# Attention score stage on the Vector engine: bias add and row maximum joined in one reducing instruction, with the matching mask fill, semaphores and PSUM release

A Trainium2 kernel in raw Bass, reviewed for correctness before it was run.

## The reference

~~~python
import math
import jax, jax.numpy as jnp
from jax import lax
import numpy as np
D_MODEL = 1024
BATCH = 1
SEQ = 1024
DEPTH = 1
DEC_BATCH = 1
DEC_SEQ = 512
PAST_LEN = 128
EPS = 1e-6
HEAD_DIM = 64
ATTN_GROUPS = ((128, 1), (512, 4), (2048, 16))
N_GROUPS = 3
HEADS_PER_GROUP = D_MODEL // 128
N_ATTN_HEADS = N_GROUPS * HEADS_PER_GROUP
ATTN_QKV_WIDTH = N_ATTN_HEADS * HEAD_DIM
ATTN_WIDTH = HEADS_PER_GROUP * HEAD_DIM
HYENA_WIDTH = D_MODEL
HYENA_ORDER = 2
SHORT_CONV = 3
FILTER_EMB = 33
N_BANDS = (FILTER_EMB - 1) // 2
FILTER_HIDDEN = 64
DECAY_TARGET = 1e-2
FAST_DECAY_PCT = 0.3
SLOW_DECAY_PCT = 1.5
NUM_BUCKETS = 32
MAX_DISTANCE = 1024
NEG_INF = -1e30
IN_SIZES = (ATTN_QKV_WIDTH, ATTN_QKV_WIDTH, ATTN_QKV_WIDTH, ATTN_WIDTH, 3 * HYENA_WIDTH, HYENA_WIDTH, 2 * D_MODEL)
IN_WIDTH = 3 * ATTN_QKV_WIDTH + ATTN_WIDTH + 4 * HYENA_WIDTH + 2 * D_MODEL
kernel_name = 'hybrid_dilated_attn_hyena_encoder'
def _split_points():
    return [int(c) for c in np.cumsum(IN_SIZES)[:-1]]
def _rms_norm(x, g):
    xf = x.astype(jnp.float32)
    y = xf * lax.rsqrt(jnp.mean(xf * xf, axis=-1, keepdims=True) + EPS)
    return (y * g.astype(jnp.float32)).astype(x.dtype)
def _t5_bucket(rel):
    half = NUM_BUCKETS // 2
    max_exact = half // 2
    n = jnp.abs(rel)
    nf = jnp.maximum(n, 1).astype(jnp.float32)
    large = max_exact + (jnp.log(nf / max_exact) / math.log(MAX_DISTANCE / max_exact) * (half - max_exact)).astype(jnp.int32)
    large = jnp.minimum(large, half - 1)
    return jnp.where(rel > 0, half, 0) + jnp.where(n < max_exact, n, large)
def _dilated_window_attention(q, k, v, bias_table, window, dilation):
    b, s, h, hd = q.shape
    r = dilation
    blk = window // (2 * dilation)
    lr = s // r
    nb = -(-lr // blk)
    lp = nb * blk
    def to_sub(t):
        t = t.reshape(b, lr, r, h, hd).transpose(0, 2, 1, 3, 4)
        return jnp.pad(t, ((0, 0), (0, 0), (0, lp - lr), (0, 0), (0, 0)))
    def neighbours(t):
        t = jnp.pad(t, ((0, 0), (0, 0), (blk, blk), (0, 0), (0, 0))).reshape(b, r, nb + 2, blk, h, hd)
        return jnp.concatenate([t[:, :, :-2], t[:, :, 1:-1], t[:, :, 2:]], axis=3)
    qb = to_sub(q).reshape(b, r, nb, blk, h, hd).astype(jnp.float32)
    kb = neighbours(to_sub(k)).astype(jnp.float32)
    vb = neighbours(to_sub(v)).astype(jnp.float32)
    qi = jnp.arange(blk)[:, None]
    kj = jnp.arange(3 * blk)[None, :] - blk
    delta = kj - qi
    bias = bias_table.astype(jnp.float32)[_t5_bucket(delta * r)].transpose(2, 0, 1)
    key_sub = jnp.arange(nb)[:, None, None] * blk + kj[None]
    valid = (jnp.abs(delta) <= blk)[None] & (key_sub >= 0) & (key_sub < lr)
    logits = jnp.einsum('brnqhd,brnkhd->brnhqk', qb, kb) * (hd ** -0.5) + bias
    logits = jnp.where(valid[:, None], logits, NEG_INF)
    m = jnp.max(logits, axis=-1, keepdims=True)
    p = jnp.exp(logits - m)
    den = jnp.sum(p, axis=-1)
    o = jnp.einsum('brnhqk,brnkhd->brnqhd', p, vb) / jnp.swapaxes(den, -1, -2)[..., None]
    lse = m[..., 0] + jnp.log(den)
    o = o.reshape(b, r, lp, h, hd)[:, :, :lr].transpose(0, 2, 1, 3, 4).reshape(b, s, h, hd)
    lse = jnp.swapaxes(lse, -1, -2).reshape(b, r, lp, h)[:, :, :lr].transpose(0, 2, 1, 3).reshape(b, s, h)
    return o, lse
def _hyena_filters(length, w1, b1, w2, b2, w3, b3, w4, freq):
    f32 = jnp.float32
    t = jnp.linspace(0.0, 1.0, length, dtype=f32)[:, None]
    ang = (2.0 * math.pi / length) * jnp.arange(length, dtype=f32)[:, None]
    bands = jnp.linspace(1e-4, N_BANDS - 1, N_BANDS, dtype=f32)[None]
    z = jnp.concatenate([t, jnp.cos(ang * bands), -jnp.sin(ang * bands)], axis=-1)
    fr = freq.astype(f32)
    hdn = jnp.sin(fr * (z @ w1.astype(f32) + b1.astype(f32)))
    hdn = jnp.sin(fr * (hdn @ w2.astype(f32) + b2.astype(f32)))
    hdn = jnp.sin(fr * (hdn @ w3.astype(f32) + b3.astype(f32)))
    filt = hdn @ w4.astype(f32)
    max_decay = math.log(DECAY_TARGET) / FAST_DECAY_PCT
    min_decay = math.log(DECAY_TARGET) / SLOW_DECAY_PCT
    deltas = jnp.abs(jnp.linspace(min_decay, max_decay, HYENA_WIDTH, dtype=f32))
    decay = jnp.exp(-t * deltas[None])
    return filt.reshape(length, HYENA_ORDER, 2, HYENA_WIDTH) * decay[:, None, None]
def _long_conv(z, h_fwd, h_bwd, skip):
    length = z.shape[1]
    c = z.shape[-1]
    kcirc = jnp.concatenate([h_fwd, jnp.zeros((1, c), jnp.float32), h_bwd[:0:-1]], axis=0)
    zf = z.astype(jnp.float32)
    spec = jnp.fft.rfft(zf, n=2 * length, axis=1) * jnp.fft.rfft(kcirc, axis=0)[None]
    y = jnp.fft.irfft(spec, n=2 * length, axis=1)[:, :length]
    return y + zf * skip.astype(jnp.float32)
def _layer(x, rel_bias, pre_g, post_g, w_in, conv_w, conv_b, fw1, fb1, fw2, fb2, fw3, fb3, fw4, ffreq, skip, w_br_a, w_br_h, w_out):
    b, s, _ = x.shape
    f32 = jnp.float32
    hn = _rms_norm(x, pre_g)
    proj = jnp.einsum('bsd,de->bse', hn, w_in)
    q, k, v, gate_a, u_hy, gate_h, merge = jnp.split(proj, _split_points(), axis=-1)
    q = q.reshape(b, s, N_GROUPS, HEADS_PER_GROUP, HEAD_DIM)
    k = k.reshape(b, s, N_GROUPS, HEADS_PER_GROUP, HEAD_DIM)
    v = v.reshape(b, s, N_GROUPS, HEADS_PER_GROUP, HEAD_DIM)
    outs, lses = [], []
    for g, (window, dilation) in enumerate(ATTN_GROUPS):
        o_g, lse_g = _dilated_window_attention(q[:, :, g], k[:, :, g], v[:, :, g], rel_bias[:, g * HEADS_PER_GROUP:(g + 1) * HEADS_PER_GROUP], window, dilation)
        outs.append(o_g)
        lses.append(lse_g)
    wts = jax.nn.softmax(jnp.stack(lses), axis=0)
    attn = jnp.einsum('gbsh,gbshd->bshd', wts, jnp.stack(outs)).reshape(b, s, ATTN_WIDTH).astype(x.dtype)
    attn_branch = jnp.einsum('bse,ed->bsd', attn * jax.nn.silu(gate_a), w_br_a)
    up = jnp.pad(u_hy, ((0, 0), (1, 1), (0, 0)))
    u_c = up[:, :-2] * conv_w[0] + up[:, 1:-1] * conv_w[1] + up[:, 2:] * conv_w[2] + conv_b
    hv, hx1, hx2 = jnp.split(u_c, 3, axis=-1)
    filt = _hyena_filters(s, fw1, fb1, fw2, fb2, fw3, fb3, fw4, ffreq)
    zz = hx1.astype(f32) * _long_conv(hv, filt[:, 0, 0], filt[:, 0, 1], skip[0])
    zz = hx2.astype(f32) * _long_conv(zz, filt[:, 1, 0], filt[:, 1, 1], skip[1])
    hy = zz.astype(x.dtype)
    hy_branch = jnp.einsum('bse,ed->bsd', hy * jax.nn.silu(gate_h), w_br_h)
    g_a, g_h = jnp.split(merge, 2, axis=-1)
    merged = jax.nn.sigmoid(g_a) * attn_branch + jax.nn.sigmoid(g_h) * hy_branch
    out = jnp.einsum('bsd,de->bse', merged, w_out)
    return x + _rms_norm(out, post_g)
def setup_inputs(seed: int = 0) -> dict:
    key = jax.random.key(seed)
    ks = jax.random.split(key, 20)
    def nrm(k, shape, scale):
        return scale * jax.random.normal(k, shape, jnp.float32)
    D, L = D_MODEL, DEPTH
    return {
        'x_prompt': nrm(ks[0], (BATCH, SEQ, D), 1.0),
        'x_sample': nrm(ks[1], (DEC_BATCH, DEC_SEQ, D), 1.0),
        'rel_bias': nrm(ks[2], (NUM_BUCKETS, N_ATTN_HEADS), 0.2),
        'pre_norm_g': 1.0 + nrm(ks[3], (L, D), 0.1),
        'post_norm_g': 1.0 + nrm(ks[4], (L, D), 0.1),
        'w_in': nrm(ks[5], (L, D, IN_WIDTH), D ** -0.5),
        'conv_w': nrm(ks[6], (L, SHORT_CONV, 3 * HYENA_WIDTH), SHORT_CONV ** -0.5),
        'conv_b': nrm(ks[7], (L, 3 * HYENA_WIDTH), 0.02),
        'filt_w1': nrm(ks[8], (L, FILTER_EMB, FILTER_HIDDEN), FILTER_EMB ** -0.5),
        'filt_b1': nrm(ks[9], (L, FILTER_HIDDEN), 0.1),
        'filt_w2': nrm(ks[10], (L, FILTER_HIDDEN, FILTER_HIDDEN), FILTER_HIDDEN ** -0.5),
        'filt_b2': nrm(ks[11], (L, FILTER_HIDDEN), 0.1),
        'filt_w3': nrm(ks[12], (L, FILTER_HIDDEN, FILTER_HIDDEN), FILTER_HIDDEN ** -0.5),
        'filt_b3': nrm(ks[13], (L, FILTER_HIDDEN), 0.1),
        'filt_w4': nrm(ks[14], (L, FILTER_HIDDEN, HYENA_ORDER * 2 * HYENA_WIDTH), 0.05 * FILTER_HIDDEN ** -0.5),
        'filt_freq': 1.0 + nrm(ks[15], (L, FILTER_HIDDEN), 0.1),
        'hyena_skip': nrm(ks[16], (L, HYENA_ORDER, HYENA_WIDTH), 1.0),
        'w_branch_a': nrm(ks[17], (L, ATTN_WIDTH, D), ATTN_WIDTH ** -0.5),
        'w_branch_h': nrm(ks[18], (L, HYENA_WIDTH, D), HYENA_WIDTH ** -0.5),
        'w_out': nrm(ks[19], (L, D, D), D ** -0.5),
    }
def reference(x_prompt, x_sample, rel_bias, pre_norm_g, post_norm_g, w_in, conv_w, conv_b, filt_w1, filt_b1, filt_w2, filt_b2, filt_w3, filt_b3, filt_w4, filt_freq, hyena_skip, w_branch_a, w_branch_h, w_out):
    def run(x):
        for l in range(DEPTH):
            x = _layer(x, rel_bias, pre_norm_g[l], post_norm_g[l], w_in[l], conv_w[l], conv_b[l], filt_w1[l], filt_b1[l], filt_w2[l], filt_b2[l], filt_w3[l], filt_b3[l], filt_w4[l], filt_freq[l], hyena_skip[l], w_branch_a[l], w_branch_h[l], w_out[l])
        return x
    y_prompt = run(x_prompt)
    y_sample = run(x_sample)
    return (y_prompt, y_sample)
_drawn_inputs = setup_inputs
def setup_inputs(seed=0):
    import zlib
    import numpy as np
    out = dict(_drawn_inputs(seed))
    spreads = {}
    factors = {'rel_bias': 2.904}
    for name, (base, spread) in spreads.items():
        noise = np.random.default_rng([zlib.crc32(name.encode()), seed]).standard_normal(out[name].shape)
        drawn = base * np.exp(spread * noise) if base else spread * noise
        out[name] = __import__('jax').numpy.asarray(drawn.astype(out[name].dtype))
    for name, factor in factors.items():
        out[name] = (out[name] * factor).astype(out[name].dtype)
    return out
~~~

## The kernel before

This version passed the check below.

Parts that the change does not touch are left out, as marked.

~~~python
import itertools
import math
from contextlib import ExitStack
import numpy as np
import concourse.bass as bass
import concourse.mybir as mybir
ALU = mybir.AluOpType
ACT = mybir.ActivationFunctionType
AX = mybir.AxisListType
F32, FP16, I32 = mybir.dt.float32, mybir.dt.float16, mybir.dt.int32
P = 128
D = 1024
KD = D // P
SP, SS = 1024, 512
T = SP + SS
NT = T // P
BANK = 512
HD = 64
HEADS = 8
GROUPS = ((128, 1), (512, 4), (2048, 16))
QKV = len(GROUPS) * HEADS * HD
AW = HEADS * HD
HW = AW // 2
HH = HEADS // 2
WC = 256
BLK = 64
NEG = -1e30
NBUCK = 32
MAXDIST = 1024
FEMB, FHID = 33, 64
EPS = 1e-6
OFF_GA = 3 * QKV
OFF_U = OFF_GA + AW
OFF_GH = OFF_U + 3 * D
OFF_MG = OFF_GH + D
INW = OFF_MG + 2 * D
PADC = BLK
COL_P = PADC
COL_S = PADC + SP + PADC
HC = COL_S + SS + PADC
SPANS = (COL_P, COL_P + BANK, COL_S)
FQ = 256
NQ = D // FQ
RAD = 8
VPAIRS = 7
BW = 3 * P
BROW = 2 * 2 * P - 1
OW = HW + 2 * HH
# ... lines 49 to 55 left out
def stride(g, seq):
    return min(GROUPS[g][1], (SP, SS)[seq] // P)
def bias_tables():
    hot = np.zeros((NBUCK, 3 * BANK), np.float32)
    mask = np.zeros((HEADS, 3 * BANK), np.float32)
    for g, seq, col, reach in ((0, 0, 0, BROW // 2), (1, 0, 0, BROW // 2), (2, 0, 0, P - 1), (2, 1, 2 * P - 1, P - 1)):
        dilation, r = GROUPS[g][1], stride(g, seq)
        for i, apart in enumerate(range(-reach, reach + 1)):
            if apart * r % dilation == 0 and abs(apart * r) <= BLK * dilation:
                hot[bucket(np.array(apart * r)), g * BANK + col + i] = 1.0
            else:
                mask[:, g * BANK + col + i] = NEG
    return hot, mask
def filter_features(length):
# ... lines 70 to 79 left out
COMP_AT = {A2R: (0, 0), A2N: (0, 1), A0: (0, 2), A4: (0, 3), A1R: (1, 0), A3R: (1, 1), A1N: (1, 2), A3I: (1, 3)}
def dft(L, half):
# ... lines 82 to 117 left out
    units[0] += [(0, 0, addi(r), 0, 2 * w), (0, 1, addi(s), 0, 2 * w)]
    for k1, (ar, ai, negated) in enumerate(((A1R, A1N, True), (A2R, A2N, True), (A3R, A3I, False)), 1):
        for m in range(nc):
            ks = k1 + 8 * (np.arange(P) + m * P)
# ... lines 122 to 137 left out
TABS = (dft(SS, 0), dft(SS, 1))
LENS = (SP, SS)
# ... lines 140 to 142 left out
SIGNAL_TABS = used_tables(0, (0, 1), (0, 1)) + used_tables(1, (0, 1), (0, 1))
KERNEL_TABS = used_tables(0, (0, 2, 3), (0, 1)) + used_tables(1, (0, 1), (0, 1))
INVW = TABS[0]["inv"].shape[1]
# ... lines 146 to 149 left out
UC_W = SP + 1 + SS
# ... lines 151 to 175 left out
def value_tiles(g):
    if g == 0:
        return [(P * m, 1) for m in range(SP // P + 1)] + [(COL_S - PADC + P * m, 1) for m in range(SS // P + 1)]
    out = []
    for seq, c0, n in ((0, COL_P, SP), (1, COL_S, SS)):
        r = stride(g, seq)
        for m in range(n // P):
            out.append((c0 + m * P // (n // r) + r * (m * P % (n // r)), r))
    return out
def build(nc, ins, cst, y_p, y_s):
    dram = {}
    for name, shape in (("uc", [3 * KD, P, UC_W]), ("og", [3, T, 2, OW]), ("hy", [KD, P, T]),
                        ("hn", [P, KD * HC]), ("sums", [24, P, 4 * 2 * FQ]),
                            ("ks", [12, 2, P, 8 * 2 * FQ]), ("brow", [P, HEADS, 3 * BANK]), ("brow1", [HEADS, 3 * BANK])):
        dram[name] = nc.dram_tensor("s_" + name, shape, F32, kind="Internal")
# ... lines 191 to 193 left out
    with ExitStack() as ctx:
        def sem(name):
            return ctx.enter_context(nc.semaphore(name))
        ARENA = 53200
        mem = ctx.enter_context(nc.sbuf_tensor("mem", [P, ARENA], F32))
        ps = ctx.enter_context(nc.psum_tensor("ps", [P, 8, BANK], F32))
# ... lines 200 to 211 left out
        fcol = part(8)
        small = part(72)
        wsc = part(100)
        BASE = top[0]
        CW, CB, CG = 0, 9 * KD, 12 * KD
        NCOLS = 13 * KD
        ssq, rstd = small[:, 0:NT], small[:, NT:2 * NT]
        ssq2, rstd2 = small[:, 2 * NT:3 * NT], small[:, 3 * NT:4 * NT]
        H3_AT = ARENA - T // 2
        h3 = part(T // 2, H3_AT)
# ... lines 222 to 227 left out
        EARLY = top[0]
        NB_U, NB_A, NB_M = 3 * D // WC, 6 * 3, 22 + 4
        NB = NB_U + NB_A + NB_M
        descale = [wsc[:, b:b + 1] for b in range(NB)]
        amax, amax_all, wexp, wscale = ([wsc[:, NB + 3 * x + i:NB + 3 * x + i + 1] for i in range(3)] for x in range(4))
        XC = NB + 12
        gscaled = wsc[:, XC:XC + KD]
        gmax, gmax_all, xscale, xdescale = (wsc[:, XC + KD + i:XC + KD + i + 1] for i in range(4))
        SC = XC + KD + 4
# ... lines 237 to 255 left out
        FEAT_AT = top[0] - 2 * T - 3 * FHID - 6 * BANK
# ... lines 257 to 276 left out
        py = part(4 * FQ)
        stat = [cols[:, 2 * HH * i:2 * HH * i + 2 * HH] for i in range(6)]
        relb = small[:, 4 * NT:4 * NT + 3 * HEADS]
        assert top[0] <= ARENA
        def slab16(words):
# ... lines 282 to 287 left out
        ZC_AT = BASE + KD * HC + 2 * KD * WC
# ... lines 289 to 313 left out
        MERGED = top[0]
        mt = grid(KD, T)
        OUT = top[0]
# ... lines 317 to 328 left out
        GSC = MERGED + 12 * OW
# ... lines 330 to 335 left out
        osq = mem[:, OUT + 5 * D:OUT + 6 * D]
        mt_max = small[:, 4 * NT:4 * NT + KD * len(SPANS)]
        b_max = mt_max
        m_max, m_all_max, m_descale, m_scale = ([wsc[:, 3 * i + s:3 * i + s + 1] for s in range(3)] for i in range(4))
        o_descale, o_scale = [wsc[:, 12 + 4 * s:16 + 4 * s] for s in range(3)], wsc[:, 24:28]
        names = """ld_small ld_tabs ld_gain dve_steps ld_w0 ld_w1 w_amax w_all w_scale w_hi w_lo g_amax g_all
            root_seed g_scale rows_T cols_ok fcols_ok pads_ok n_sq n_mean n_root n_rstd n_scaled n_T n_evA n_evD
            hn_saved u_ready u_evac u_mid u_tap u_conv h_mm h_arg h_sin b_mm b_rows b_stored b_copied a_ready a_evac
            a_score a_biased a_max a_prob a_pT a_ptcopied a_ov a_oevac f_gen f_gen_used f_ge f_up f_pq f_maxed f_alled ld_bound ld_ke ld_ko ld_ftab16
            p_first p_hi p_lo f_r f_im f_y f_post
            ld_hx ld_ftab ld_itab g_cmb g_sc g_exp m_mul b_maxed b_alled b_scaled b_hi b_lo h_hi h_lo m_acc o_sq o_root o_r o_y""".split()
        S = {n: sem(n) for n in names}
# ... lines 348 to 363 left out
        NSP = len(SPANS)
        U_TILES = 3 * KD * NSP
        USEQ = [(0, 0), (1, 0), (0, 1), (1, 1), (0, 2), (1, 2)] + [(c, s) for c in range(2, 3 * KD) for s in range(NSP)]
        UPOS = {tile: n for n, tile in enumerate(USEQ)}
        NQK = 2 * 2 * NSP
        NVT = [len(value_tiles(H // 2)) // 2 for H in range(6)]
        def v_slot(H, i):
            return (sum(NVT[:H]) + i) % VPAIRS
        STEPS = NT * 2
        NSTEP = 6 * STEPS
        AHEAD = 6
# ... lines 375 to 385 left out
        FILL = [[(0, m) for m in range(NQK + 1)]] + [filler(H) for H in range(6)]
        TILES = [tile for group in FILL for tile in group]
        SEQ = {tile: n for n, tile in enumerate(TILES)}
# ... lines 389 to 397 left out
        MIX = [[FILL[H + 1][m] for m in shared(H, n, 1)] for H in range(6) for n in range(STEPS)]
        PARTS = [[FILL[H + 1][u // KD] + (u % KD,) for u in shared(H, n, KD)] for H in range(6) for n in range(STEPS)]
# ... lines 400 to 402 left out
        def ptile(H, m):
            kind = min(m // (2 * NSP), 2)
            return kind, m - 2 * NSP * kind, NB_U + 3 * H + kind
        ITEMS = [(0, q, o) for q0 in range(0, NQ, 2) for o in range(2) for q in (q0, q0 + 1)]
        ITEMS += [(1, q, o) for o in range(2) for q in range(NQ // 2)]
        NI = len(ITEMS)
        WIDE0 = ITEMS.index((1, 0, 0))
        NTILE = SP // P
# ... lines 411 to 423 left out
        FILTER_UNITS = 2 * K0_UNITS - 1
# ... lines 425 to 456 left out
        LAST = [(b, used[b] - 1) for b in range(8)]
        PR0 = [sum(8 if wide(x) else 4 for x in range(i)) for i in range(NI + 1)]
        UNITS = [(0, q, o, 0) for q in range(NQ) for o in range(2)]
        N_LONG = len(UNITS)
        UNITS += [(1, q, o, x) for q in range(NQ // 2) for o in range(2) for x in range(2)]
        N_SHORT = len(UNITS) - N_LONG
        SLOT0 = 8
        PAIRS = [(u, m) for u in range(len(UNITS)) for m in range(4 if u < N_LONG else 2)]
        NPAIR = len(PAIRS)
        SUM0 = [2 * min(u, N_LONG) + max(u - N_LONG, 0) for u in range(len(UNITS) + 1)]
        NSUM = SUM0[-1]
        def first_pair(u):
# ... lines 469 to 479 left out
        LOADS = {7: (("w", 0), ("d", 0), ("w", 1), ("w", 2), ("d", 2), ("d", 1)), 8: (("w", 3),), 9: (("w", 4), ("d", 3), ("d", 4)),
                 10: (("w", 5), ("d", 5), ("w", 6), ("d", 6)), 11: (("w", 7),), 12: (("w", 8), ("d", 7), ("d", 8), ("w", 9)),
                 13: (("w", 10), ("w", 11), ("d", 10)), 14: (("w", 12), ("d", 12), ("w", 13), ("w", 14), ("d", 14)), 15: (("w", 15),)}
        PIECES = []
# ... lines 484 to 488 left out
        NPIECE = len(PIECES)
        PRELUDE, PIECE0 = NQK + 1, 5
        DECAY_FIRST = [[decay_of(u) for u in range(len(UNITS))].index(d) for d in range(NQ + NQ // 2)]
        PIECE_END = [max(p for p in range(NPIECE) if PIECES[p][0] == i) + 1 for i in range(NI)]
# ... lines 493 to 513 left out
        M_BLOCKS = [(w_in, OFF_GA + WC * i) for i in range(2)]
# ... lines 515 to 528 left out
        MSEQ = [("ga", j, s) for s in range(2) for j in range(2)] + [("ga", j, 0) for j in (2, 3)]
        for x in range(NT):
            MSEQ += [("T", x, 0)] + others[x:x + 1]
        POS = {e: n for n, e in enumerate(MSEQ)}
        MT_A = len(MSEQ)
        MT_GH = MT_A + 2 * NSP + 2 * NSP * (KD - 2)
        MT_H = MT_GH + KD * NSP
        MT_O = MT_H + 2 * KD * NSP
# ... lines 537 to 542 left out
        HSEQ = [("m", 0, 0), ("m", 0, 1), ("m", 0, 2), ("w", 0, 0), ("w", 0, 1), ("m", 1, 0), ("w", 0, 2), ("m", 1, 1), ("m", 1, 2)]
        HSEQ += [("w", 1, s) for s in range(NSP)]
        HSEQ += [(kind, d, s) for d in range(2, KD) for kind in "mw" for s in range(NSP)]
        HPOS = {e: MT_H + n for n, e in enumerate(HSEQ)}
# ... lines 547 to 550 left out
        M_DONE = [POS["ga", 2 * i + 1, NSP - 1] + 1 for i in range(2)]
# ... lines 552 to 570 left out
        DS = [(d, s) for d in range(KD) for s in range(NSP)]
        GATES = [tile_ma(d, s) for d, s in DS] + list(range(MT_GH, MT_H)) + [tile_mh(d, s) for d, s in DS]
        BRANCH = [tile_wa(d, s) for d, s in DS] + [None] * (KD * NSP) + [tile_wh(d, s) for d, s in DS]
        N_A, N_H = KD * NSP, 2 * KD * NSP
        SPLITS = {6 * i: (4 + 2 * i, 5 + 2 * i) for i in range(1, 5)}
# ... lines 576 to 613 left out
        def w_max(dve, b):
            dve.wait_ge(ld_w(b), 16 * (b // 2 + 1))
            if b >= 3:
                dve.wait_ge(S["w_all"], b - 2)
            dve.tensor_reduce(amax[b % 3], raw_of(b).rearrange("p k c -> p (k c)"), AX.X,
                              ALU.max, apply_absolute_value=True).then_inc(S["w_amax"], 1)
        def w_allmax(pool, b):
            pool.wait_ge(S["w_amax"], b + 1)
            if b >= 3:
                pool.wait_ge(S["w_scale"], b - 2)
            pool.partition_all_reduce(amax_all[b % 3], amax[b % 3], P, bass.bass_isa.ReduceOp.max).then_inc(S["w_all"], 1)
        def w_place(b):
            return ring[b % 3] if b < NB_U + NB_A else mring[(b - NB_U - NB_A) % 4]
# ... lines 627 to 633 left out
        def power_of_two(dve, chain, settle, out, mx, low):
            chain(dve.tensor_scalar(out.bitcast(I32), mx.bitcast(I32), 0x7F800000, None, ALU.bitwise_and))
            settle()
            chain(dve.tensor_scalar(out, out, 2.0 ** -86, low, ALU.max, ALU.mult))
            settle()
        def w_power(dve, chain, settle, b):
# ... lines 640 to 656 left out
        PREPARED = NB_U + NB_A
        V_BLOCK = [NB_U + 3 * H + 2 for H in range(6)]
        SCALE, LOW, LARGEST = {}, {}, {}
        SCALE[0, 1], LOW[0, 2], LARGEST[0, 3] = V_BLOCK[0], V_BLOCK[0], V_BLOCK[0] + 1
        SCALE[FILL[0][-2]] = LOW[FILL[0][-1]] = V_BLOCK[0] + 1
        for H in range(5):
            group = FILL[H + 1]
            done = max(n for n, tile in enumerate(group) if tile[0] == H) + 1
            k, v = V_BLOCK[H] + 2, V_BLOCK[H] + 3
            LARGEST[group[1]] = k
# ... lines 667 to 671 left out
        LOW_SLOT = {LOW[tile]: n for n, tile in enumerate(FILL[0]) if tile in LOW}
# ... lines 673 to 681 left out
        def _(sp):
# ... lines 683 to 772 left out
            TAIL = PRELUDE + NSTEP - STEPS + 3
# ... lines 774 to 817 left out
            for i in range(NI):
# ... lines 819 to 823 left out
                if i >= 1:
                    sp.wait_ge(S["f_post"], 2 * i)
                c0, nch = chans(i)
                c0 += KD * (1 + o)
                sp.dma_start(planes(hx, i), uc_d[c0:c0 + nch, :, UC0[s]:UC0[s] + LENS[s]].rearrange("c p t -> p c t")
                             ).then_inc(S["ld_hx"], 16)
                if i + 1 < NI:
# ... lines 831 to 849 left out
        NSMALL, NTABS = 16 * 12, 16 * 7
        @block.gpsimd
        def _(pool):
# ... lines 853 to 858 left out
            pool.wait_ge(S["g_amax"], 1)
            pool.partition_all_reduce(gmax_all, gmax, P, bass.bass_isa.ReduceOp.max).then_inc(S["g_all"], 1)
            for b in range(3):
                w_allmax(pool, b)
# ... lines 863 to 881 left out
            for c in range(3 * KD):
# ... lines 883 to 886 left out
                if c == 5:
                    pool.wait_ge(S["f_maxed"], 2)
                    pool.partition_all_reduce(f_all_max, f_max, P, bass.bass_isa.ReduceOp.max).then_inc(S["f_alled"], 1)
                for x in range(NSP):
                    for n in early_pairs(c + 1, x):
# ... lines 892 to 906 left out
            def load_bias(H):
                g, h0 = H // 2, HH * (H % 2)
                if H >= 2:
                    pool.wait_ge(S["a_biased"], STEPS * (H - 1))
                if g < 2:
                    pool.dma_start(bwt[H % 2], skewed(g, P - 1, P, h0, BW)).then_inc(ld_bias[H % 2], 16)
# ... lines 913 to 980 left out
            def b_allmax(n):
                pool.wait_ge(S["b_maxed"], n + 1)
                pool.partition_all_reduce(b_all_max[n % 3], b_amax[n % 3], P, bass.bass_isa.ReduceOp.max).then_inc(S["b_alled"], 1)
            w_allmax(pool, M0 + 2)
            for t in range(2, NT):
# ... lines 986 to 1011 left out
            for s in range(NSP):
                pool.wait_ge(mt_maxed, s + 1)
                pool.partition_all_reduce(m_all_max[s], m_max[s], P, bass.bass_isa.ReduceOp.max).then_inc(mt_all, 1)
            for t in range(NT):
                pool.wait_ge(S["o_y"], t + 1)
# ... lines 1017 to 1021 left out
        def _(pe):
# ... lines 1023 to 1065 left out
            for g in range(3):
                mm = pe.matmul(ps[0:HEADS, g, :], relb[0:NBUCK, HEADS * g:HEADS * g + HEADS],
                               hot[0:NBUCK, BANK * g:BANK * g + BANK], start=True, stop=True)
            mm.then_inc(S["b_mm"], 1)
            def filter_layer(l):
# ... lines 1071 to 1075 left out
                if l == 2:
                    turns_ = hid[0:FHID, 0:SP].rearrange("p (m c h) -> p h m c", h=2, c=P)
                    tiles = hid[0:FHID, SP:T].rearrange("p (m h c) -> p h m c", h=2, c=P)
                    for h in range(2):
                        for s, c0, src in ((0, 0, turns_[:, h, 0:3, :]), (1, 0, turns_[:, h, 3:4, :]), (1, P, tiles[:, h, :, :])):
                            mm = pe.matmul(ps[FHID * h:FHID * h + FHID, s, c0:c0 + P * src.shape[1]], fw[0:FHID, FHID * l:FHID * l + FHID],
                                           src, start=True, stop=True)
                    mm.then_inc(S["h_mm"], 1)
                    return
                for s in range(3):
                    src = feat if l == 0 else hid
                    mm = pe.matmul(ps[0:FHID, s, :], fw[0:kk, FHID * l:FHID * l + FHID],
                                   src[0:kk, BANK * s:BANK * s + BANK], start=True, stop=True)
                mm.then_inc(S["h_mm"], 1)
            def early_pair(n):
# ... lines 1091 to 1098 left out
                for h in range(2):
                    r = slice(FHID * h, FHID * h + FHID)
                    pe.matmul(ps[:, 2 * (n % 2) + h, :], h3[r, c:c + P], early_w4[u % 3][r, :], start=True, stop=True
                              ).then_inc(S["f_gen"], 1)
            for c in range(2, 3 * KD):
# ... lines 1104 to 1131 left out
            def score_pair(n):
                N = 2 * n
                H, g, t, _ = unit(N)
                if N % STEPS == 0:
                    pe.wait_ge(S["a_evac"], SEQ[H, NQK - 1] + 1)
                    if N == 0:
                        pe.wait_ge(S["pads_ok"], 15)
                k0, kw = windows(g, t)[:2]
                if N >= 2:
                    pe.wait_ge(S["a_biased"], N)
                for x in range(2):
                    for h in range(2):
                        r = slice(HD * h, HD * h + HD)
                        mm = pe.matmul(ps[:, 2 + h, 2 * P * x:2 * P * x + kw], qt[H % 2][r, x, P * t:P * t + P],
                                       kt[H % 2][r, x, k0:k0 + kw], start=True, stop=True)
                        if x == 1:
                            mm.then_inc(S["a_score"], 1)
            def turn(N):
                H, g, t, h = unit(N)
                kw = windows(g, t)[1]
                pe.wait_ge(S["a_prob"], 2 * N + 2)
                if N >= 2:
                    pe.wait_ge(S["a_ptcopied"], N - 1)
                for x in range(2):
                    for b in range(kw // P):
                        mm = pe.transpose(ps[:, 4 + N % 2, 2 * P * x + P * b:2 * P * x + P * b + P],
                                          pr[N % 2][:, x, P * b:P * b + P], ident)
                mm.then_inc(S["a_pT"], 1)
            def value(N):
                H, g, t, h = unit(N)
                vs = windows(g, t)[3]
                if h == 0:
                    pe.wait_ge(S["a_evac"], SEQ[H, NQK + max(vs) // 2] + 1)
                pe.wait_ge(S["a_ptcopied"], N + 1)
                if h == 0 and N >= 4:
# ... lines 1167 to 1343 left out
        def _(act):
# ... lines 1345 to 1397 left out
            for c in range(3 * KD):
# ... lines 1399 to 1407 left out
                act.activation(o, u[:, 1:1 + UC_W], ACT.Identity, scale=cols[:, CW + 3 * KD + c:CW + 3 * KD + c + 1],
                               bias=cols[:, CB + c:CB + c + 1]).then_inc(S["u_mid"], 1)
                if c in (3, 5, 7):
                    sine((c - 3) // 2)
# ... lines 1412 to 1445 left out
            def prob(N):
                H, g, t, h = unit(N)
                kw = windows(g, t)[1]
                o = stat[N // 2 % 6]
                act.wait_ge(S["a_max"], N + 1)
                if N >= 2:
                    act.wait_ge(S["a_pT"], N - 1)
                for x in range(2):
                    c = h + 2 * x
                    act.activation(pr[N % 2][:, x, 0:kw], lg[N % 2][:, x, 0:kw], ACT.Exp, bias=o[:, c:c + 1],
                                   accum_out=o[:, c + HH:c + HH + 1]).then_inc(S["a_prob"], 1)
            def copy(N):
                kw = windows(unit(N)[1], unit(N)[2])[1]
                act.wait_ge(S["a_pT"], N + 1)
                if N >= 2:
                    act.wait_ge(S["a_ov"], N - 1)
                act.activation(pt[N % 2][:, :, 0:kw], ps[:, 4 + N % 2, :].rearrange("p (x c) -> p x c", x=2)[:, :, 0:kw],
                               ACT.Copy).then_inc(S["a_ptcopied"], 1)
            def result(n):
# ... lines 1465 to 1467 left out
                act.wait_ge(S["a_prob"], 4 * n + 4)
                act.activation(ot[n % 3][:, HW:OW], stat[n % 6], ACT.Copy)
                act.activation(ot[n % 3][:, 0:HW], ps[:, 6 + n % 2, 0:HW], ACT.Copy).then_inc(S["a_oevac"], 1)
            def piece_hi(p, z):
# ... lines 1472 to 1647 left out
        def _(dve):
# ... lines 1649 to 1659 left out
            def evac(n):
# ... lines 1661 to 1663 left out
                dve.scalar_tensor_tensor(dst[:, 1], ps[:, n % 4, :], gscaled[:, k:k + 1], dst[:, 0], ALU.mult, ALU.subtract
                                         ).then_inc(S["n_evD"], 1)
            dve.tensor_reduce(gmax, cols[:, CG:CG + KD], AX.X, ALU.max, apply_absolute_value=True).then_inc(S["g_amax"], 1)
            dve.wait_ge(S["g_all"], 1)
            power_of_two(dve, chain, settle, xdescale, gmax_all, 2.0 ** -15 * 2.0 ** math.ceil(math.log2(2 * math.sqrt(D))))
# ... lines 1669 to 1704 left out
            TWO_PI = 2.0 * math.pi
            HI = float(np.float32(6.28125))
            LO = float(np.float32(TWO_PI - HI))
            ROUND = float(1.5 * 2 ** 23)
            LIM = float(np.float32(3.1415925))
            def argument(l):
                rows_, w, banks = (FHID, T, 3) if l < 2 else (P, T // 2, 2)
                val, trn, arg = (xt[0:rows_, a:a + 2, :].rearrange("p a c -> p (a c)")[:, 0:w] for a in (0, 6, 3))
                dve.wait_ge(S["h_mm"], l + 1)
                chain(dve.tensor_scalar(val.rearrange("p (a c) -> p a c", a=banks), ps[0:rows_, 0:banks, 0:w // banks],
                                        fcol[0:rows_, l:l + 1], fcol[0:rows_, 3:4], ALU.add, ALU.mult))
                settle()
                chain(dve.tensor_scalar(trn, val, 1.0 / TWO_PI, ROUND, ALU.mult, ALU.add))
                settle()
                chain(dve.tensor_scalar(trn, trn, -ROUND, None, ALU.add))
                settle()
                chain(dve.scalar_tensor_tensor(val, trn, -HI, val, ALU.mult, ALU.add))
                settle()
                chain(dve.scalar_tensor_tensor(val, trn, -LO, val, ALU.mult, ALU.add))
                settle()
                dve.tensor_scalar(arg, val, LIM, -LIM, ALU.min, ALU.max).then_inc(S["h_arg"], 1)
            RT = math.sqrt(0.5)
            def early_filter(n):
                u, m = PAIRS[n]
                s, q, o, half = UNITS[u]
                if m == 0:
                    d = decay_of(u)
                    dve.wait_ge(ld_dec[d % 2], 16 * (4 * (d // 2) + 3 + o))
                    if u >= 2:
                        dve.wait_ge(S["f_ge"], SUM0[u - 1])
                for x in range(2):
                    t = 2 * m + x
                    h, src = taps_of(u)[:, t, :], ps[:, 2 * (n % 2) + x, :]
                    dve.wait_ge(S["f_gen"], 2 * n + x + 1)
                    d = decay_tiles(decay_of(u))[:, t:t + 1, FQ * half:FQ * half + FQ]
                    op = dve.scalar_tensor_tensor(h.rearrange("p (e c) -> p e c", e=2), src.rearrange("p (e c) -> p e c", e=2),
                                                  f_scale, d.to_broadcast([P, 2, FQ]), ALU.mult, ALU.mult)
                    if t == 0:
                        chain(op)
                        settle()
                        chain(dve.memset(h[0:1, FQ:2 * FQ], 0.0))
                        chain(dve.tensor_tensor(h[0:1, 0:FQ], src[0:1, 0:FQ], d[0:1, 0, :], ALU.add))
                        settle()
                        op = dve.tensor_scalar(h[0:1, 0:FQ], h[0:1, 0:FQ], f_scale[0:1, :], None, ALU.mult)
                    op.then_inc(S["f_gen_used"], 1)
            def taps_bound():
                dve.wait_ge(S["ld_bound"], 32)
                dve.tensor_reduce(f_max[:, 0:1], bound_w4, AX.X, ALU.max, apply_absolute_value=True).then_inc(S["f_maxed"], 1)
                dve.tensor_reduce(f_max[:, 1:2], bound_skip, AX.X, ALU.max, apply_absolute_value=True).then_inc(S["f_maxed"], 1)
            def taps_scale():
                dve.wait_ge(S["f_alled"], 1)
                chain(dve.scalar_tensor_tensor(f_negative, f_all_max[:, 0:1], float(FHID), f_all_max[:, 1:2], ALU.mult, ALU.add))
                settle()
                power_of_two(dve, chain, settle, f_descale, f_negative, 2.0 ** -11)
                chain(dve.reciprocal(f_scale, f_descale))
                chain(dve.tensor_scalar(f_negative, f_descale, -1.0, None, ALU.mult))
                chain(dve.tensor_copy(f_masked, f_descale))
                settle()
                chain(dve.memset(f_masked[0:1, :], 0.0))
                settle()
            for c in range(3 * KD):
                u, o = ub[c % 2], ut[c % 3]
                if c % 2 == 0 and c // 2 + 2 < PREPARED:
                    w_split(dve, chain, settle, c // 2 + 2)
                if c % 2 == 0 and c // 2 + 3 < PREPARED:
                    w_max(dve, c // 2 + 3)
                dve.wait_ge(S["u_mid"], c + 1)
                dve.scalar_tensor_tensor(o, u[:, 0:UC_W], cols[:, CW + c:CW + c + 1], o, ALU.mult, ALU.add
                                         ).then_inc(S["u_tap"], 1)
                dve.wait_ge(S["u_tap"], c + 1)
                dve.scalar_tensor_tensor(o, u[:, 2:2 + UC_W], cols[:, CW + 6 * KD + c:CW + 6 * KD + c + 1], o,
                                         ALU.mult, ALU.add).then_inc(S["u_conv"], 1)
                if c in (2, 4, 6):
                    argument((c - 2) // 2)
                for s in range(NSP):
                    for n in early_pairs(c + 1, s):
                        early_filter(n)
                if c == 5:
                    taps_bound()
                if c == 6:
                    taps_scale()
            def scored(N):
                H, g, t, h = unit(N)
                _, kw, b0, _, edge = windows(g, t)
                l = lg[N % 2]
                c0, c1 = 0, kw
                if edge is not None:
                    c0, c1 = (edge[1], kw) if edge[0] == 0 else (0, edge[0])
                if N % STEPS == 0:
                    dve.wait_ge(ld_bias[H % 2], 16 * (H // 2 + 1 if H < 4 else 4))
                dve.wait_ge(S["a_score"], N + 1)
                if N >= 2:
                    dve.wait_ge(S["a_prob"], 2 * N - 2)
                if edge is not None:
                    chain(dve.memset(l[:, :, edge[0]:edge[1]], NEG))
                    settle()
                bias = (bwt if g < 2 else b2t)[H % 2][:, h:h + 3:2, b0 + c0:b0 + c1]
                dve.tensor_tensor(l[:, :, c0:c1], ps[:, 2 + N % 2, :].rearrange("p (x c) -> p x c", x=2)[:, :, c0:c1], bias,
                                  ALU.add).then_inc(S["a_biased"], 1)
                dve.wait_ge(S["a_biased"], N + 1)
                n = N // 2
                if h == 0 and n >= 6:
                    dve.wait_ge(S["a_oevac"], n - 5)
                dve.tensor_reduce(stat[n % 6][:, h:h + 3:2], l[:, :, 0:kw], AX.X, ALU.max, negate=True
                                  ).then_inc(S["a_max"], 1)
            def look_ahead(H, m):
                prepare(H, m, lambda b: w_power(dve, chain, settle, b), lambda b: w_low(dve, b), lambda b: w_max(dve, b))
            def lanes(p, c0):
                return px[p % 2][:, c0:c0 + 3:2, :]
            def piece_first(p):
                dve.wait_ge(ld_piece[p % 2], 16 * (p // 2 + 1))
                x = px[p % 2].rearrange("p n m -> p (n m)")
                chain(dve.tensor_tensor(x[:, 4 * FQ:6 * FQ], x[:, 0:2 * FQ], x[:, 2 * FQ:4 * FQ], ALU.subtract))
                settle()
                dve.tensor_tensor(x[:, 6 * FQ:8 * FQ], x[:, 0:2 * FQ], x[:, 2 * FQ:4 * FQ], ALU.add).then_inc(S["p_first"], 1)
            def piece_second(p):
                dve.wait_ge(S["p_first"], p + 1)
                chain(dve.scalar_tensor_tensor(lanes(p, 1), lanes(p, 5), -RT, lanes(p, 0), ALU.mult, ALU.add))
                settle()
                chain(dve.scalar_tensor_tensor(lanes(p, 0), lanes(p, 5), RT, lanes(p, 0), ALU.mult, ALU.add))
            def piece_low(p, z):
                dve.wait_ge(S["p_hi"], 2 * p + z + 1)
                settle()
                dve.tensor_tensor(piece_part(p, z, 1), px_half(p, 1 - z), piece_part(p, z, 0), ALU.subtract
                                  ).then_inc(S["p_lo"], 1)
            def pieces(slot):
                for p in piece_at(slot, 3):
                    piece_low(p, 0)
                for p in piece_at(slot, 4):
                    piece_low(p, 1)
                for p in piece_at(slot, 1):
                    piece_first(p)
                for p in piece_at(slot, 2):
                    piece_second(p)
            for slot, tile in enumerate(FILL[0]):
                look_ahead(*tile)
                pieces(slot)
            scored(0)
            for N in range(NSTEP):
                if N + 1 < NSTEP:
                    scored(N + 1)
                if N >= 1:
                    for H, m in MIX[N - 1]:
                        look_ahead(H, m)
                pieces(PRELUDE + N)
            def time_butterfly(i):
                for u in tt[i]:
                    wait_ready(dve, u)
                if i >= 1:
                    wait_ready(dve, uz[i - 1][7])
                settle()
                def A(c):
                    return signal[:, c, :]
                dve.wait_ge(S["f_up"], i + 1)
                lower = ps[:, 4:6, :]
                chain(dve.tensor_tensor(signal[:, A2R:A2N + 1, :], lower, upper, ALU.subtract))
                dve.tensor_tensor(signal[:, A0:A4 + 1, :], lower, upper, ALU.add).then_inc(bank_free[5], 1)
                settle()
                wait_free(dve, tt[i][1])
                dve.scalar_tensor_tensor(A(A1N), A(A4), RT, ps[:, 6, :], ALU.mult, ALU.add).then_inc(bank_free[7], 1)
                dve.scalar_tensor_tensor(A(A3I), A(A4), -RT, ps[:, 6, :], ALU.mult, ALU.add).then_inc(bank_free[6], 1)
                chain(dve.scalar_tensor_tensor(A(A1R), A(A2N), RT, ps[:, 4, :], ALU.mult, ALU.add))
                dve.scalar_tensor_tensor(A(A3R), A(A2N), -RT, ps[:, 4, :], ALU.mult, ALU.add).then_inc(bank_free[4], 1)
            def product_long(i, p):
                ur, um = uz[i][2 * p], uz[i][2 * p + 1]
                g = PR0[i] + p
                for u, out, done, part_ in ((ur, pq[p % 2], "f_r", 0), (um, pq[2 + p % 2], "f_y", 1)):
                    wait_ready(dve, u)
                    if g >= 2:
                        dve.wait_ge(S[done], g - 1)
                    for b in range(2):
                        z = ps[:, fbank(u), FQ * b:FQ * b + FQ]
                        o = out[:, 4 * FQ * b:4 * FQ * b + 4 * FQ].rearrange("p (k a c) -> p k a c", k=2, a=2)
                        k = kf[:, p, b:b + 2, :, :]
                        if part_ == 1 and p == 0:
                            zz = z.unsqueeze(1).to_broadcast([P, 2, FQ])
                            kl = kfl[:, FQ * b:FQ * b + 2 * FQ].rearrange("p (k c) -> p k c", k=2)
                            chain(dve.tensor_tensor(o[:, :, 0, :], zz, kl, ALU.mult))
                            op = dve.tensor_tensor(o[:, :, 1, :], zz, k[:, :, 1, :], ALU.mult)
                        else:
                            op = dve.tensor_tensor(o.rearrange("p k a c -> p (k a) c"),
                                                   z.unsqueeze(1).to_broadcast([P, 4, FQ]),
                                                   k.rearrange("p k a c -> p (k a) c"), ALU.mult)
                        if b == 0:
                            chain(op)
                        else:
                            op.then_inc(bank_free[fbank(u)], 1)
                settle()
                wait_free(dve, um)
                pi = pq[2 + p % 2]
                dve.tensor_tensor(pi[:, 0:4 * FQ], pi[:, 0:4 * FQ], pi[:, 4 * FQ:8 * FQ], ALU.add).then_inc(S["f_im"], 1)
            def product_wide(i, n):
                p, x = n // 2, n % 2
                a = pq[n % 2]
                g = PR0[i] + n
# ... lines 1900 to 1938 left out
            def recombine(i, h):
# ... lines 1940 to 1945 left out
                U, V, E, X, G = iv_u, b1, b0, iv_b, iv_g
# ... lines 1947 to 2006 left out
            def span_max(s):
                for j in range(4):
                    m_waitfree(dve, POS["T", 4 * s + j, 0])
                c = b_max[:, 4 * s:4 * s + 4]
                chain(dve.tensor_reduce(c, at[:, :, BANK * s:BANK * s + BANK], AX.X, ALU.max, apply_absolute_value=True))
                settle()
                dve.tensor_reduce(b_amax[s], c, AX.X, ALU.max).then_inc(S["b_maxed"], 1)
            def b_power(n):
                s = n % NSP
# ... lines 2016 to 2022 left out
            def tile_max(s):
                dve.tensor_reduce(b_amax[s], b_max[:, KD * s:KD * s + KD], AX.X, ALU.max).then_inc(S["b_maxed"], 1)
            def tile_lo(n):
                dve.wait_ge(S["h_hi"], n + 1)
# ... lines 2027 to 2032 left out
            for t in range(NT):
# ... lines 2034 to 2038 left out
                dve.wait_ge(ld_og[t % 2], 16 * (t // 2 + 1))
                chain(dve.tensor_tensor(low, nm[:, 0], nm[:, 1], ALU.min))
                settle()
                chain(dve.tensor_tensor(low, low, nm[:, 2], ALU.min))
                settle()
                dve.tensor_tensor(e, low.unsqueeze(1).to_broadcast([P, 3, 2, HH]), nm, ALU.subtract).then_inc(S["g_sc"], 1)
# ... lines 2045 to 2091 left out
            def span_largest(s):
                settle()
                dve.tensor_reduce(m_max[s], mt_max[:, s:s + NSP * (KD - 1) + 1:NSP], AX.X, ALU.max).then_inc(mt_maxed, 1)
            def span_power(s):
                dve.wait_ge(mt_all, s + 1)
# ... lines 2097 to 2105 left out
            for ns, n in enumerate(GATES):
# ... lines 2107 to 2122 left out
                if N_A <= ns < N_H:
# ... lines 2124 to 2128 left out
                    dve.wait_ge(S["m_mul"], x + 1)
                    chain(dve.tensor_reduce(b_max[:, x:x + 1], h, AX.X, ALU.max, apply_absolute_value=True))
                    if s >= 1 and d == 0:
                        settle()
# ... lines 2133 to 2151 left out
                else:
# ... lines 2153 to 2157 left out
                    dve.wait_ge(S["m_acc"], x + 1)
                    chain(dve.tensor_reduce(mt_max[:, x:x + 1], mt[:, d, c], AX.X, ALU.max, apply_absolute_value=True))
                    if d < KD - 1:
                        continue
# ... lines 2162 to 2177 left out
            for t in range(NT):
# ... lines 2179 to 2182 left out
                dve.wait_ge(S["o_sq"], 4 * t + 4)
                chain(dve.tensor_reduce(r, ssq2[:, a:a + 4], AX.X, ALU.add))
                settle()
                dve.tensor_scalar(r, r, 1.0 / D, EPS, ALU.mult, ALU.add).then_inc(S["o_r"], 1)
# ... lines 2187 to 2208 left out
INPUTS = ("x_prompt", "x_sample", "rel_bias", "pre_norm_g", "post_norm_g", "w_in", "conv_w", "conv_b", "filt_w1", "filt_b1",
          "filt_w2", "filt_b2", "filt_w3", "filt_b3", "filt_w4", "filt_freq", "hyena_skip", "w_branch_a", "w_branch_h", "w_out")
def kernel(**inputs):
# ... lines 2212 to 2215 left out
    for name in INPUTS:
        arrays["in_" + name] = np.ascontiguousarray(inputs[name])
        ins[name] = nc.dram_tensor("in_" + name, arrays["in_" + name].shape, F32, kind="ExternalInput").ap()
    for name, a in constants().items():
        arrays["c_" + name] = a
        kind = FP16 if a.dtype == np.float16 else F32
        cst[name] = nc.dram_tensor("c_" + name, a.shape, kind, kind="ExternalInput").ap()
    y_p = nc.dram_tensor("y_prompt", (1, SP, D), F32, kind="ExternalOutput").ap()
    y_s = nc.dram_tensor("y_sample", (1, SS, D), F32, kind="ExternalOutput").ap()
# ... lines 2225 to 2228 left out
~~~

## The change

The score stage used to add the bias to the PSUM logits in one Vector instruction and then read the sum again in a `tensor_reduce` for the negated row maximum. The new version does both in one pass with `tensor_tensor_reduce`, once per lane `x`. It stores the sum scaled by -1.0 and takes a running minimum from 1e38, so the accumulator is minus the row maximum, which the softmax uses as its bias. The edge fill changes sign to match, and a one-element copy after the `a_max` wait gives the `a_biased` signal that releases the PSUM bank.

~~~diff
--- before.py
+++ after.py
@@ -1795,19 +1795,22 @@
                 dve.wait_ge(S["a_score"], N + 1)
                 if N >= 2:
                     dve.wait_ge(S["a_prob"], 2 * N - 2)
                 if edge is not None:
-                    chain(dve.memset(l[:, :, edge[0]:edge[1]], NEG))
+                    chain(dve.memset(l[:, :, edge[0]:edge[1]], -NEG))
                     settle()
                 bias = (bwt if g < 2 else b2t)[H % 2][:, h:h + 3:2, b0 + c0:b0 + c1]
-                dve.tensor_tensor(l[:, :, c0:c1], ps[:, 2 + N % 2, :].rearrange("p (x c) -> p x c", x=2)[:, :, c0:c1], bias,
-                                  ALU.add).then_inc(S["a_biased"], 1)
-                dve.wait_ge(S["a_biased"], N + 1)
                 n = N // 2
                 if h == 0 and n >= 6:
                     dve.wait_ge(S["a_oevac"], n - 5)
-                dve.tensor_reduce(stat[n % 6][:, h:h + 3:2], l[:, :, 0:kw], AX.X, ALU.max, negate=True
-                                  ).then_inc(S["a_max"], 1)
+                for x in range(2):
+                    op = dve.tensor_tensor_reduce(l[:, x, c0:c1], ps[:, 2 + N % 2, 2 * P * x + c0:2 * P * x + c1], bias[:, x], -1.0, 1e38, ALU.add, ALU.min,
+                                                  stat[n % 6][:, h + 2 * x:h + 2 * x + 1])
+                    if x == 0:
+                        chain(op)
+                op.then_inc(S["a_max"], 1)
+                dve.wait_ge(S["a_max"], N + 1)
+                dve.tensor_copy(small[0:1, 71:72], small[0:1, 71:72]).then_inc(S["a_biased"], 1)
             def look_ahead(H, m):
                 prepare(H, m, lambda b: w_power(dve, chain, settle, b), lambda b: w_low(dve, b), lambda b: w_max(dve, b))
             def lanes(p, c0):
                 return px[p % 2][:, c0:c0 + 3:2, :]
~~~

## The check

The check is the build for the chip, then a run in the instruction-level simulator with its race detector on. The run must end, and the outputs must be finite and agree with the reference within bounds. The ways it can end:

A. it passes
B. a data race: two accesses to the same memory (SBUF, PSUM or DRAM) that nothing orders, a PSUM bank conflict among them
C. a semaphore race: a wait that different increments can meet, or an increment or clear that is not ordered with a wait and can change what the wait sees
D. deadlock or hang: instructions wait on each other for ever, whether the build finds the cycle, the simulator stops, or the run times out
E. NaN or inf turns up in an output or on the way
F. wrong values: finite, but they differ from the reference by more than the check allows
G. a read of memory that was never written or still holds another tile's data, or an access out of bounds
H. the build refuses the kernel: no space, an operand or instruction that the hardware rules do not allow, or a check of the builder such as low-precision accumulation
I. the chip stops the program with an error

## The review, before the run

**Values in `lg` and their reader.** This is the riskiest place. The arguments `-1.0, 1e38, ALU.add, ALU.min` give out = -(score + bias) and accumulator = min(1e38, out) = -max(score + bias). So `stat[n % 6]` keeps its old meaning, minus the row maximum. `lg` does not: it now holds the negated logits. The edge fill `dve.memset(l[:, :, edge[0]:edge[1]], -NEG)` agrees, because a masked position is now +1e30.

The only reader of `lg` shown is `prob`, which the diff leaves alone: `act.activation(pr[N % 2][:, x, 0:kw], lg[N % 2][:, x, 0:kw], ACT.Exp, bias=o[:, c:c + 1], accum_out=...)`. It passes no `scale`. The Trainium skill's "ScalarE: Activation LUTs" page gives func(scale * in + bias). With unit scale this is exp(-logit - max), where exp(logit - max) is needed. `scale=-1.0` would be required.

With numbers: for group 0, `bias_tables` leaves only |apart| <= 64 unmasked, at most 129 relative positions. A 256-key window therefore has at least 127 masked keys per query. Their bias is about -1e30, so the stored value is +1e30. With max near 3, Exp sees 1e30 - 3 and returns +inf in fp32. Edge columns filled with `-NEG` do the same. The first `prob(0)` already writes inf to `pr`, and its `accum_out` is inf. The value products then mix inf with zeros and opposite signs, giving NaN. The group merge and both outputs inherit it.

If the scale did not reach the elementwise output, the `-NEG` edge fill would still be +1e30 and overflow. No reading of the instruction rescues the unchanged `prob`.

**PSUM banks 2 and 3.** PE writes them after `pe.wait_ge(S["a_biased"], N)`. The copy that increments `a_biased` follows `dve.wait_ge(S["a_max"], N + 1)`, so both lane reads are done first. Safe.

**Counts.** `a_max` rises once per N, on the x = 1 operation; ACT waits for N + 1. `a_biased` rises once per N, on the copy; PE and the bias loader keep their old thresholds. No semaphore gains a second producer. Safe.

**Lane 0 ordering.** Lane 0 is only chained, but lane 1 follows on the same in-order queue and carries `a_max`. `product_long` already releases a bank the same way. Safe.

**Reuse of `lg` and `stat`.** `a_prob >= 2N - 2` covers both lanes of `prob(N - 2)`. The `a_oevac >= n - 5` wait now stands before the first write of `stat`, which is correct since the reducing instruction writes it. It waits on a result six pairs old, so holding the PSUM bank through it closes no cycle.

**The dummy copy.** `small` has 72 columns. `relb` starts at 4·12 = 48 and has 24 columns, so column 71 is its last and partition 0 holds loaded data. PE's bias-table matmuls read it earlier in PE's queue than the score matmul DVE has waited on. `mt_max` uses the column only after attention. Successive copies are separated by the next `a_max` wait. No uninitialised read or race found.

**Shapes and coverage.** Each lane is [P, c1 - c0] on all three operands. The offset `2 * P * x + c0` matches the old rearranged view. The fill and the add together cover 0:kw. The reduction skips the edge columns, which cannot hold the maximum.

**Build.** There is one PSUM and one SBUF tensor input, fp32 throughout, with a [P, 1] accumulator. A small doubt remains about the builder's support for this instruction.

Least trust: the sign of `lg` between `scored` and the unchanged Exp in `prob`.

A 2%, B 2%, C 1%, D 1%, E 85%, F 3%, G 1%, H 4%, I 1%

Forecast: E.

## The result

The version produced NaN or inf.

~~~text
NonfiniteError: dt.float32@mem_set+44212:[[53200, 128], [1, 256]]_acted has 18336 nonfinite elements, 55.95703125%
~~~

## The repair

A later version passed the same check. Against the failing version:

~~~diff
--- before.py
+++ after.py
@@ -1446,19 +1446,19 @@
             def prob(N):
                 H, g, t, h = unit(N)
                 kw = windows(g, t)[1]
                 o = stat[N // 2 % 6]
                 act.wait_ge(S["a_max"], N + 1)
                 if N >= 2:
                     act.wait_ge(S["a_pT"], N - 1)
                 for x in range(2):
                     c = h + 2 * x
-                    act.activation(pr[N % 2][:, x, 0:kw], lg[N % 2][:, x, 0:kw], ACT.Exp, bias=o[:, c:c + 1],
+                    act.activation(pr[N % 2][:, x, 0:kw], lg[N % 2][:, x, 0:kw], ACT.Exp, scale=-1.0, bias=o[:, c:c + 1],
                                    accum_out=o[:, c + HH:c + HH + 1]).then_inc(S["a_prob"], 1)
             def copy(N):
                 kw = windows(unit(N)[1], unit(N)[2])[1]
                 act.wait_ge(S["a_pT"], N + 1)
                 if N >= 2:
                     act.wait_ge(S["a_ov"], N - 1)
                 act.activation(pt[N % 2][:, :, 0:kw], ps[:, 4 + N % 2, :].rearrange("p (x c) -> p x c", x=2)[:, :, 0:kw],
                                ACT.Copy).then_inc(S["a_ptcopied"], 1)
             def result(n):
~~~

## Why

**The fault.** The change negated what is stored in `lg` and left the reader of `lg` as it was.

In `scored`, `dve.tensor_tensor_reduce(l[:, x, c0:c1], ..., -1.0, 1e38, ALU.add, ALU.min, ...)` stores -(score + bias). Its minimum goes to `stat` and is minus the row maximum, as before. The edge fill became `dve.memset(l[:, :, edge[0]:edge[1]], -NEG)`, which is +1e30.

In `prob`, ACT still ran `act.activation(pr[N % 2][:, x, 0:kw], lg[N % 2][:, x, 0:kw], ACT.Exp, bias=o[:, c:c + 1], ...)` with no `scale`. That computes exp(-l - max) where exp(l - max) is needed. Masked positions hold about +1e30, so their exponential overflows fp32.

**The message, counted.** It reports 18336 nonfinite elements, 55.95703125%. That makes 32768 elements in all, or 128 partitions by 256 columns. This is one lane of a score tile with `kw` = 256.

Suppose a group 0 tile at one end of a sequence, with 64 padding columns.
- `bias_tables` leaves |apart| <= 64 unmasked, so each of 128 queries has 129 keys, 16512 in all.
- The padding removes 64 + 63 + ... + 1 = 2080 of them and leaves 14432 valid positions.
- 32768 - 14432 = 18336, exactly the number reported.

So every masked position is nonfinite and every valid one is finite. The edge fill alone accounts for 64 × 128 = 8192. The other 10144 are positions whose bias carries `NEG`. They overflow only if -1.0 reached the stored element, so the count also shows that the stored logits themselves were negated.

The valid positions were finite but wrong as well, since they held exp(-l - max). The nonfinite check stopped the run before any comparison of outputs.

**The repair.** It adds `scale=-1.0` to the Exp in `prob` and touches nothing else. ACT then computes exp(-1.0 × (-(score + bias)) - max) = exp(l - max), and a masked +1e30 becomes about -1e30, whose exponential is 0. This cures the fault: the sign is put right for valid and masked positions alike, and the whole check, reference comparison included, passed.

The rest of the change stays in the passing version. The lane loop, the moved `a_oevac` wait, the `a_max` wait and the one-element `dve.tensor_copy(small[0:1, 71:72], small[0:1, 71:72])` that raises `a_biased` therefore needed no repair.

**Not settled.** `windows` and the layout of `lg` are left out, so the tie of offset 44212 to `lg` is an inference from the shape and the count. The count fits a tile at either end of a sequence. In queue order the first candidate is `prob(0)`, but the message gives no N. What the outputs would have held had the run gone on was not run.

## On a chip

Yes: a chip would compute wrong softmax weights, because the arithmetic itself is wrong and valid keys get exp(-l - max) while masked keys give Exp its largest inputs instead of its smallest. This rests on the kernel's code and on the formula func(scale * in + bias) in the Trainium skill's page "ScalarE: Activation LUTs". That page does not say which value Exp returns for a finite input near 1e30, so inf itself on a chip is not shown, and nothing shown suggests the chip would stop with an error.

## The review in hindsight

The review named the cause and chose the right letter. The deciding step was to leave the diff and read the consumer: "The only reader of `lg` shown is `prob`, which the diff leaves alone", and then to note "It passes no `scale`." Working the mask with numbers, "+1e30" into an Exp, turned a sign error into a forecast of inf rather than of finite wrong values. The repair it proposed, `scale=-1.0`, is the one that passed.

Its doubt about whether the scale reaches the elementwise output is settled by the reported count, since the edge fill alone would give 8192 and not 18336. It could have predicted that count for an edge tile from `BLK` and the window width, but the forecast did not need it. The semaphore, PSUM and dummy-copy checks it closed as safe are borne out as far as the simulated check goes, because those lines stand unchanged in the passing version.

## What to carry to other kernels

When a fused instruction changes the sign or scale of a stored tensor, list every reader of that tensor and redo its formula, including readers on other engines that the diff does not touch. An auxiliary output that keeps its old meaning, here the negated row maximum in `stat`, does not show that the main output kept its own. Put the mask constant through the reader by hand: a value chosen to vanish in an Exp overflows once its sign is flipped. When a nonfinite count is reported, compare it with the number of masked positions, since an exact match points at the handling of the mask, its sign being one thing to check.
